# A change to a kernel

A Trainium2 kernel in Tile. Each change is traced through the code before it is run; then its result is given, and at the end why.

## The inputs

From the reference program:

~~~python
D_MODEL = 1024
BATCH = 1
SEQ = 1024
DEPTH = 2
GRID_W = 64
CTX_LEN = 256
HEAD_DIM = 64
GROUP_W = D_MODEL // 4
N_HEADS = GROUP_W // HEAD_DIM
N_KV_HEADS = N_HEADS // 2
GQ = N_HEADS // N_KV_HEADS
KV_W = N_KV_HEADS * HEAD_DIM
IN_W = 5 * GROUP_W + 2 * (GROUP_W + 2 * KV_W)
SHORT_CONV = 3
CONF_CONV = 31
WINDOW = 128
Q_BLOCK = 128
N_EXPERTS = 16
EXPERT_FF = D_MODEL
CAPACITY_FACTOR = 2
ROPE_THETA = 10000.0
EPS = 1e-6
kernel_name = "hybrid_headgroup_ec_moe_diffusion_trunk"
_drawn_inputs = setup_inputs
def setup_inputs(seed: int = 0) -> dict:
    key = jax.random.key(seed)
    ks = jax.random.split(key, 24)
    f32 = jnp.float32
    nrm = lambda k, shape, scale: jax.random.normal(k, shape, f32) * scale
    d = D_MODEL
    return {
        "x": nrm(ks[0], (BATCH, SEQ, d), 1.0),
        "c": nrm(ks[1], (BATCH, d), 1.0),
        "ctx": nrm(ks[2], (BATCH, CTX_LEN, d), 1.0),
        "c_ctx": nrm(ks[3], (d,), 1.0),
        "ada_w": nrm(ks[4], (DEPTH, d, 6 * d), 0.5 * d ** -0.5),
        "ada_b": nrm(ks[5], (DEPTH, 6 * d), 0.01),
        "norm1_g": 1.0 + nrm(ks[6], (DEPTH, d), 0.01),
        "norm2_g": 1.0 + nrm(ks[7], (DEPTH, d), 0.01),
        "w_in": nrm(ks[8], (DEPTH, d, IN_W), d ** -0.5),
        "conv_a_w": nrm(ks[9], (DEPTH, SHORT_CONV, GROUP_W), SHORT_CONV ** -0.5),
        "conv_b_w": nrm(ks[10], (DEPTH, CONF_CONV, GROUP_W), CONF_CONV ** -0.5),
        "conv_b_b": nrm(ks[11], (DEPTH, GROUP_W), 0.01),
        "conv_ln_g": 1.0 + nrm(ks[12], (DEPTH, GROUP_W), 0.01),
        "conv_ln_b": nrm(ks[13], (DEPTH, GROUP_W), 0.01),
        "sink": nrm(ks[14], (DEPTH, N_HEADS), 1.0),
        "q_norm_g": 1.0 + nrm(ks[15], (DEPTH, HEAD_DIM), 0.01),
        "k_norm_g": 1.0 + nrm(ks[16], (DEPTH, HEAD_DIM), 0.01),
        "w_out": nrm(ks[17], (DEPTH, d, d), d ** -0.5),
        "router_w": nrm(ks[18], (DEPTH, d, N_EXPERTS), d ** -0.5),
        "w_gate": nrm(ks[19], (DEPTH, N_EXPERTS, d, EXPERT_FF), d ** -0.5),
        "w_up": nrm(ks[20], (DEPTH, N_EXPERTS, d, EXPERT_FF), d ** -0.5),
        "w_down": nrm(ks[21], (DEPTH, N_EXPERTS, EXPERT_FF, d), EXPERT_FF ** -0.5),
        "final_g": 1.0 + nrm(ks[22], (d,), 0.01),
    }
def setup_inputs(seed=0):
    import zlib
    import numpy as np
    out = dict(_drawn_inputs(seed))
    spreads = {}
    factors = {'ctx': 3.51,
     'ada_b': 3.838,
     'norm1_g': 8.0,
     'norm2_g': 57.296,
     'conv_b_b': 64.0,
     'conv_ln_g': 200.0,
     'conv_ln_b': 200.0,
     'sink': 8.0,
     'q_norm_g': 64.0,
     'k_norm_g': 64.0,
     'final_g': 181.562,
     'c_ctx': 2.777,
     'conv_b_w': 3.505}
    for name, (base, spread) in spreads.items():
        noise = np.random.default_rng([zlib.crc32(name.encode()), seed]).standard_normal(out[name].shape)
        drawn = base * np.exp(spread * noise) if base else spread * noise
        out[name] = __import__('jax').numpy.asarray(drawn.astype(out[name].dtype))
    for name, factor in factors.items():
        out[name] = (out[name] * factor).astype(out[name].dtype)
    return out
~~~

## The kernel

This version passes the check below. Parts that the changes do not touch are left out, as marked.

~~~python
import itertools
from contextlib import ExitStack, nullcontext
import concourse.bass as bass
import concourse.tile as tile
from concourse import mybir
from concourse.masks import make_identity
from concourse._compat import with_exitstack
F32 = mybir.dt.float32
F32R = mybir.dt.float32r
BF = mybir.dt.bfloat16
I32 = mybir.dt.int32
U32 = mybir.dt.uint32
# ... lines 13 to 17 left out
D = 1024
S = 1024
C = 256
NE = 16
EPS = 1e-6
PUMP_A = 1
ADA1 = 2
EV = (0, 2)
XPB = 8
PR = {"S": 0, "T": 50, "V": 0, "X": 100}
# ... lines 28 to 34 stand in the diff
RA = (6, 4)
RB = 2
YB = (1, 2)
MB = ((11, 5, 5), (14, 5, 4))
NEG = -1.0e30
CPRI = 400
GRP = {"ab": 0, "ac": 256, "ah": 512, "bv": 768, "bg": 1024, "cq": 1280, "ckv": 1536, "dq": 1792, "dkv": 2048}
def bcast(ap, n, off, width):
    return bass.AP(tensor=ap.tensor, offset=ap.offset + off, ap=[[0, n], [1, width]])
class Trunk:
    def __init__(self, tc, ctx, t, out, layers=2, experts=NE):
# ... lines 46 to 49 left out
        self.cp = ctx.enter_context(tc.tile_pool(name="cp", bufs=1))
        self.dp = ctx.enter_context(tc.tile_pool(name="dp", bufs=1, space=DRAM))
# ... lines 52 to 55 left out
        self.xs = [t["x"]] + [self.dp.tile([S, D], F32, name=f"xacc{i}") for i in range(2)]
        self.xcs = [t["ctx"], self.dp.tile([C, D], F32, name="xcacc")]
        self.h2 = [self.dp.tile([S, D], F32, name=f"h2_{i}") for i in range(2)]
        self.hc2 = self.dp.tile([C, D], F32, name="hc2")
        self.cd = {g: self.dp.tile([S, 512], F32, name="spill_" + g) for g in "cd"}
# ... lines 61 to 64 left out
        self.affc = self.cp.tile([NE, C], F32, name="affc")
        self.n1T = self.cp.tile([128, 2, 8], F32, name="n1T")
        self.small_consts()
    def small_consts(self):
# ... lines 69 to 77 left out
        nc.vector.tensor_scalar(self.seg, self.seg, float(NE), 512.0, op0=OP.is_ge, op1=OP.mult)
        tmp = self.tc.tile_pool(name="tmp", bufs=1)
# ... lines 80 to 97 left out
    def split(self, src, hi, lo):
        a = self.nc.scalar.activation(hi, src, AF.Copy)
        self.mark = self.nc.vector.tensor_sub(lo, src, hi.bitcast(F32))
        return a, self.mark
# ... lines 102 to 140 left out
    def ada_bias(self, l, g, sp):
        nc = self.nc
        bias = sp.tile([128, 4, 128], F32, name="abias", bufs=1)
# ... lines 144 to 158 left out
    def ada0(self, l, stage, sp, ps, pq):
        nc, t = self.nc, self.t
        bias = self.ada_bias(l, 0, sp)
        n1T = self.n1T[:, l]
        for hf in range(2):
# ... lines 164 to 182 left out
    def ada(self, l, g, stage, kn, sp, ps):
        nc = self.nc
        bias = self.ada_bias(l, g, sp)
# ... lines 186 to 197 left out
    def norm_a(self, src, n, xp, sp, fast=False):
        nc = self.nc
        ss = sp.tile([128, n], F32, name="ss")
        xt = []
        for c in range(n):
            x = xp.tile([128, D], F32, name="xt")
# ... lines 204 to 207 left out
        rs = self.rstd(sp, ss, n, D, nc.vector if fast else nc.gpsimd)
# ... lines 209 to 215 left out
        return xt
    def norm_b(self, l, r, xt, hh, hl, sp, pt):
        nc = self.nc
        n = len(xt)
        for k in range(8):
# ... lines 221 to 223 left out
            for c in range(n):
                nc.tensor.transpose(p[:, c * 128:c * 128 + 128], xt[c][:, k * 128:k * 128 + 128], self.idn)
            w = n * 128
            f = sp.tile([128, 512], F32, name="full")
            if k % 2:
                nc.scalar.activation(f[:, :w], p[:, :w], AF.Identity, scale=mT[:, r, 1, kq:kq + 1], bias=mT[:, r, 0, kq:kq + 1])
# ... lines 230 to 233 left out
            yield k
    def load_w(self, w, c0, wh, wl):
        nc = self.nc
        r = []
        for q in range(4):
            h = wh.tile([128, 2, 256], F32R, name="wh")
            raw = wl.tile([128, 2, 256], F32, name="wr", tag="w")
            nc.sync.dma_start(raw, w[256 * q:256 * q + 256, c0:c0 + 256].rearrange("(k p) f -> p k f", p=128))
            lo = wl.tile([128, 2, 256], F32R, name="wl", tag="w")
            self.split(raw, h, lo)
            r.append((h, lo))
        return r
    def mm3(self, p, lh, ll, rh, rl, first, last):
        nc = self.nc
        nc.tensor.matmul(p, lh, rh, start=first, stop=False)
        nc.tensor.matmul(p, lh, rl, start=False, stop=False)
        self.pe_mark = nc.tensor.matmul(p, ll, rh, start=False, stop=last)
    def mm_ch(self, p, W, cb, H, k):
        wh, wl = W[k // 2]
        cs = slice(cb * 128, cb * 128 + 128)
        self.mm3(p, wh[:, k % 2, cs], wl[:, k % 2, cs], H[0][:, k], H[1][:, k], k == 0, k == 7)
    def proj_tok(self, p, W, H, c):
        cs = slice(c * 128, c * 128 + 128)
        for k in range(8):
            wh, wl = W[k // 2]
            self.mm3(p, H[0][:, k, cs], H[1][:, k, cs], wh[:, k % 2], wl[:, k % 2], k == 0, k == 7)
    def layer_front(self, l):
        nc, tc, t = self.nc, self.tc, self.t
        need = l < self.layers - 1 or self.layers == 1
        if self.layers == 1:
            need = True
        self.need = need
        XO = 15
        CO = 15 + S + 15
        UL = CO + C + 15
        UC = S + 15 + C
        with ExitStack() as outer:
# ... lines 271 to 279 stand in the diff
                wh, wl, hp = pool(st, "wh", WHB), pool(st, "wl", WLB), pool(st, "hp", 1)
                mm, pt, ps = pool(st, "mm", 4, space=PSUM), pool(st, "pt", 2, space=PSUM), pool(st, "ps", 2, space=PSUM)
                rst, ph1 = ExitStack(), ExitStack()
# ... lines 283 to 289 stand in the diff
                ready = []
                def load():
                    c0 = next(loads, None)
                    if c0 is not None:
                        ready.append(self.load_w(w, c0, wh, wl))
                adst = (adr.tile([128, 2, 512], F32, name="raw") for _ in itertools.count())
                adg = itertools.chain(*(self.ada(l, g, adst, 2, adr, ps) for g in range(1 + l, 3)))
                par = self.layer_params(l, lp)
                if l == 0:
                    self.ada_in(sp, ps)
                    X = self.norm_a(self.xs[l][0:512], 4, xp, sp)
                    def stage():
                        for z in (u.rearrange("p b f -> p (b f)"), yT[:, 0:2].rearrange("p b f -> p (b f)")):
                            yield z[:, :2048].rearrange("p (k f) -> p k f", k=4)
                        for z in ("ch", "cl"):
                            yield hp.tile([128, 8, 256], F32R, name=z).bitcast(F32).rearrange("p a b -> p (a b)").rearrange(
                                "p (k f) -> p k f", k=4)
                        for z in ("hh1", "hl1"):
                            v = hp.tile([128, 8, 512], F32R, name=z).bitcast(F32)
                            yield v[:, 0:4]
                            yield v[:, 4:8]
                    a0 = self.ada0(0, stage(), adr, ps, pt)
                    self.pump(a0, 4)
                    load()
                    self.pump(a0, 4)
                else:
                    X = self.norm_a(self.xs[l][0:512], 4, xp, sp, True)
                    with tc.issue_after(self.ld_mark.ins), tc.issue_after(self.sc_marks[0].ins), tc.issue_after(self.sc_marks[1].ins):
                        load()
                        self.pump(adg, ADA1)
                if l:
                    with tc.issue_after(self.sc_marks[0].ins), tc.issue_after(self.sc_marks[1].ins):
                        self.param_T(l, par, sp, ps)
                else:
                    self.param_T(l, par, sp, ps)
                for a0, a1 in ((0, XO), (XO + S, CO), (CO + C, UL)):
                    nc.gpsimd.memset(u[:, :, a0:a1], 0.0)
                bg = pc = None
                def take(g, cb, p, n, yo, uo, po):
                    q = p[:, :n]
                    if g == "bg":
                        nc.scalar.activation(u[:, cb, uo:uo + n], q, AF.Sigmoid)
                    elif g == "bv":
                        nc.vector.tensor_mul(u[:, cb, uo:uo + n], u[:, cb, uo:uo + n], q)
                    elif g == "ac":
                        nc.scalar.activation(pc[:, cb, po:po + n], q, AF.Copy)
                    elif g == "ah":
                        nc.vector.tensor_mul(pc[:, cb, po:po + n], pc[:, cb, po:po + n], q)
                    else:
                        nc.scalar.activation(yT[:, cb, yo:yo + n], q, AF.Copy)
                def tick(i):
                    self.pump_b(bg, PUMP_I[i])
                    with tc.issue_after(self.pe_mark.ins):
                        self.pump(adg, 1)
                XS = [(512, 512 * i, XO + 512 * i, 1 + 512 * i) for i in range(2)]
                H = [None] * 3
                hh0 = tp.tile([128, 8, 512], F32R, name="hh0")
                toks = [(0, 0, XS[0]), (1, 1, (256, S + 15, CO, 3 + S)), (2, 0, XS[1])]
                W = ready.pop(0)
                load()
                for i, r, P in toks:
                    H[i] = [hh0 if z + str(i) == "hh0" else hp.tile([128, 8, P[0]], F32R, name=z + ("0", "", "1")[i])
                            for z in (("ch", "cl") if r else ("hh", "hl"))]
                    on = need or not r
# ... lines 354 to 359 left out
                    if i < 2:
                        with ExitStack() as q:
                            if l and not i:
                                q.enter_context(tc.issue_after(self.sc_marks[0].ins))
                                q.enter_context(tc.issue_after(self.sc_marks[1].ins))
                            X = self.norm_a(*((self.xs[l][512:1024], 4) if i else (self.xcs[l], 2)), xp, sp)
                    if on:
                        for cb in range(2):
                            take("bg", cb, pp[cb], *P)
                ph1.close()
                self.tables(l, par, pool(rst, "tab", 1, side="right"))
                cdp = pool(rst, "cdp", 4, side="right")
                sp = pool(rst, "spr", 2, side="right")
                for g in order[1:]:
                    W = ready.pop(0)
                    load()
# ... lines 376 to 382 stand in the diff
                            nc.gpsimd.memset(pc[:, :, a0:a1], 0.0)
                        KV = {z: self.prep_kv(z, cdc[z], kp, pt) for z in "dc"}
                    if g[0] in "ab":
                        for i, r, P in toks:
                            if r and not need:
                                continue
                            for cb in range(2):
# ... lines 390 to 394 left out
                            if g == "ab" and i == 0:
                                Q0 = {}
                                for n, z in enumerate("dc"):
                                    Q0[0, 0, z] = [[hh0[:, 4 * n + 2 * v + w] for w in range(2)] for v in range(2)]
                                    self.prep_q(0, 0, self.load_q(z, 0, 0, kp), Q0[0, 0, z], pt, "pt")
                        if g == "bv":
                            bg = self.conv_taps(par, u, yT, UC if need else S)
# ... lines 402 to 404 left out
                    for i, r, P in toks:
                        if r:
                            if need or not q:
# ... lines 408 to 410 left out
                                nc.scalar.activation(cdc[grp][:, :, o:o + 256], p, AF.Copy)
                                if grp == "d":
                                    self.norm_ctx(par, cdc["d"], q, sp)
                                tick(0)
                            continue
                        for c in range(0, 4, 2):
                            cd = cdp.tile([128, 2, 256], F32, name="cd")
# ... lines 418 to 420 left out
                            nc.scalar.activation(cd, p, AF.Copy)
                            ch = i * 2 + c
                            dst = self.cd[grp][ch * 128:ch * 128 + 256].rearrange("(c p) f -> p c f", p=128)
                            if not q:
                                nc.gpsimd.dma_start(dst[:, :, 384:], cd[:, :, 128:])
                            rt = self.rope(par, grp, q, cd, cdp, ch, sp)
                            nc.gpsimd.dma_start(dst[:, :, o:o + rt.shape[2]], rt)
# ... lines 428 to 440 stand in the diff
                with self.tc.high_priority(-LOWP):
                    self.pump(gen, n)
            else:
                with self.tc.issue_after(self.mark.ins):
                    self.pump(gen, n)
    def pump(self, gen, n):
        for _ in range(n):
            if next(gen, None) is None:
                return
    def layer_params(self, l, lp):
        nc, t = self.nc, self.t
        par = {}
        sink = lp.tile([128, 4], F32, name="sink")
        nc.sync.dma_start(sink, bcast(t["sink"], 128, l * 4, 4))
        par["sink"] = sink
        par["pT"] = lp.tile([128, 2, 37], F32, name="pT")
        return par
    def tables(self, l, par, tp):
        nc, t = self.nc, self.t
        for n in ("cos", "sin"):
            par[n] = tp.tile([128, 8, 64], F32, name=n)
            nc.sync.dma_start(par[n], t[n].rearrange("(c p) d -> p c d", p=128))
        for n, src in (("q", "q_norm_g"), ("k", "k_norm_g")):
            gtile = tp.tile([128, 64], F32, name="g" + n)
            nc.sync.dma_start(gtile, bcast(t[src], 128, l * 64, 64))
            par["g" + n] = gtile
            for tab in ("cos", "sin"):
                x = tp.tile([128, 8, 64], F32, name=tab + "_" + n)
                nc.vector.tensor_mul(x, par[tab], gtile[:, None, :].to_broadcast([128, 8, 64]))
                par[tab + "_" + n] = x
    def param_T(self, l, par, sp, ps):
# ... lines 472 to 481 left out
        nc.vector.tensor_copy(par["pT"], p[:, :128].rearrange("p (b f) -> p b f", b=2)[:, :, :37])
    def conv_a(self, par, pc, yT, need, pool):
        nc = self.nc
        pT = par["pT"]
        for b in range(2):
            for y0, p0, n in ((0, 0, 512), (512, 512, 512), (S + 15, S + 2, C)):
                if n == C and not need:
# ... lines 489 to 491 left out
                nc.scalar.activation(a, pc[:, b, p0:p0 + n], AF.Copy, scale=pT[:, b, 34:35])
                for k in (1, 2):
                    nc.vector.scalar_tensor_tensor(a, pc[:, b, p0 + k:p0 + k + n], pT[:, b, 34 + k:35 + k], a,
                                                   op0=OP.mult, op1=OP.add)
                nc.vector.tensor_mul(yT[:, b, y0:y0 + n], yT[:, b, y0:y0 + n], a)
    def conv_taps(self, par, u, yT, n):
        nc = self.nc
        pT = par["pT"]
        for k in range(31):
            for b in range(2):
                o, x = yT[:, 2 + b, :n], u[:, b, k:k + n]
                if k == 0:
                    nc.scalar.activation(o, x, AF.Identity, scale=pT[:, b, 0:1], bias=pT[:, b, 31:32])
                else:
                    nc.vector.scalar_tensor_tensor(o, x, pT[:, b, k:k + 1], o, op0=OP.mult, op1=OP.add)
                yield 1
    def conv_ln(self, par, u, yT, n):
        nc = self.nc
        pT = par["pT"]
        a = yT[:, 2:4]
        segs = [(0, 0, 512), (512, 512, 512)]
        if n > S:
            segs.append((S + 15, S, C))
        sp, ps = self.bgp
        ss = sp.tile([128, 10], F32, name="lnss")
        nch = 8 if n == S else 10
        for a0, y0, w in segs:
            p = ps.tile([128, 512], F32, name="pb")
            for b in range(2):
                nc.tensor.matmul(p[:, :w], self.mean, a[:, b, a0:a0 + w], start=b == 0, stop=b == 1)
            sq = u
            for b in range(2):
                nc.vector.tensor_sub(a[:, b, a0:a0 + w], a[:, b, a0:a0 + w], p[:, :w])
                nc.scalar.activation(sq[:, b, a0:a0 + w], a[:, b, a0:a0 + w], AF.Square)
                yield 1
            p = ps.tile([128, 512], F32, name="pb")
            for c in range(w // 128):
                for b in range(2):
                    nc.tensor.matmul(p[:, c:c + 1], sq[:, b, a0 + c * 128:a0 + c * 128 + 128], self.mean[:, 0:1],
                                     start=b == 0, stop=b == 1)
            nc.vector.tensor_copy(ss[:, y0 // 128:(y0 + w) // 128], p[:, :w // 128])
            yield 1
        rs = self.rstd(sp, ss[:, :nch], nch, 1.0)
        yield 1
        for a0, y0, w in segs:
            p = ps.tile([128, 512], F32, name="pb")
            for c in range(w // 128):
                ch = y0 // 128 + c
                nc.tensor.matmul(p[:, c * 128:c * 128 + 128], rs[:, ch:ch + 1].to_broadcast([128, 128]), self.idn,
                                 start=True, stop=True)
# ... lines 542 to 554 stand in the diff
        sq = sq[:, :n]
        nc.scalar.activation(sq, v, AF.Square)
        ss = sp.tile([128, n], F32, name="hss")
        nc.vector.tensor_reduce(ss, sq, axis=AX.X, op=OP.add)
        return self.rstd(sp, ss, n, 64, nc.gpsimd)
    def norm_ctx(self, par, cd, q, sp):
        nc = self.nc
        n = 4 if q else 2
        o = 0 if q else 256
        g = par["gq" if q else "gk"]
        for c in range(2):
            v = cd[:, c, o:o + n * 64].rearrange("p (h d) -> p h d", d=64)
            rs = self.head_rms(v, n, sp)
            nc.vector.tensor_mul(v, v, rs[:, :, None].to_broadcast([128, n, 64]))
            nc.vector.tensor_mul(v, v, g[:, None, :].to_broadcast([128, n, 64]))
    def rope(self, par, grp, q, cd, cdp, ch, sp):
# ... lines 571 to 575 left out
        rt = cdp.tile([128, 512], F32, name="rt", tag="cd")
        xc, xs, rt = (z[:, :2 * n] for z in (xc, xs, rt))
        sfx = ""
        vs = [cd[:, c, :n].rearrange("p (h d) -> p h d", d=64) for c in range(2)]
        if grp == "d":
# ... lines 581 to 583 left out
            nc.scalar.activation(sq.rearrange("p (c h) d -> p c (h d)", c=2), cd[:, :, :n], AF.Square)
# ... lines 585 to 587 left out
            rs = self.rstd(sp, ss, 2 * h, 64, nc.gpsimd)
            for c in range(2):
                nc.vector.tensor_mul(vs[c], vs[c], rs[:, c * h:c * h + h, None].to_broadcast([128, h, 64]))
        for c in range(2):
            for z, nm in ((xc, "cos"), (xs, "sin")):
                nc.vector.tensor_mul(z[:, c * n:c * n + n].rearrange("p (h d) -> p h d", d=64), vs[c],
                                     par[nm + sfx][:, ch + c, None, :].to_broadcast([128, h, 64]))
        o, xc, xs = (z.rearrange("p (g b d) -> p g b d", b=2, d=16) for z in (rt, xc, xs))
# ... lines 596 to 602 stand in the diff
            qp = E(tc.tile_pool(name="qp", bufs=4, reuse_waits="tile"))
            ld = E(tc.tile_pool(name="ld", bufs=2, reuse_waits="tile"))
            wk = E(tc.tile_pool(name="wk", bufs=2, reuse_waits="tile"))
            pS = E(tc.tile_pool(name="pS", bufs=2, space=PSUM, reuse_waits="tile"))
            pc = E(tc.tile_pool(name="pc", bufs=1, space=PSUM, reuse_waits="tile"))
            pb = E(tc.tile_pool(name="pb", bufs=3, space=PSUM, reuse_waits="tile"))
            self.bgp = (wk, pb)
            blocks = [(h, pr) for h in range(2) for pr in range(2)]
            groups = []
            for h, pr in blocks:
                big = [[(h, pr, qb, g) for g in "dc"] for qb in range(4 * h, 4 * h + 4)]
                if self.need and h == 0:
                    for i, qb in ((1, 8), (3, 9)):
                        big[i] = big[i] + [(2, pr, qb, g) for g in "dc"]
                groups.append([(j, u[k:k + 2]) for j, u in enumerate(big) for k in range(0, len(u), 2)])
            X = {}
# ... lines 619 to 621 left out
            def prep(h, pr, g):
                if h == 2:
                    q = [[qp.tile([128, 256], F32R, name=z + "c", bufs=4) for z in ("QH", "QL")] for _ in range(2)]
                elif pr:
                    q = [[qp.tile([128, 512], F32R, name=z) for z in ("QH", "QL")] for _ in range(2)]
                else:
                    o = 0 if g == "d" else 4
                    q = [[q0[:, o + 2 * v + w] for w in range(2)] for v in range(2)]
                self.prep_q(pr, h, X.pop((h, pr, g), cdc[g]), q, pb)
                Q[h, pr, g] = q
            def score(u, rs):
                h, pr, qb, g = u
                return Unit(self, (par, g, pr, qb, (Q[h, pr, g],) + KV[g], wk, pS, pc, pb), rs)
            def value(pair):
                d, c, rs = pair
                self.attn_value((d, c), rs, yT, wk, pb)
            with tc.manual_schedule(engines={nc.tensor.engine}):
                early()
                prev = None
# ... lines 641 to 647 stand in the diff
                            prev[0].tr(9)
                            prev[1].tr(1)
                        d.score(9)
                        d.expo()
                        if prev:
                            prev[1].tr(9)
                            value(prev)
                        self.pump_b(bg, PUMP_A)
                        c.score(1)
                        d.tr(1)
                        c.score(9)
# ... lines 659 to 664 stand in the diff
                            if self.need and h == 0 and b == 0:
                                for g in "dc":
                                    prep(2, pr, g)
                            if nxt and b == 1:
                                for g in "dc":
                                    load(*nxt, g)
                            if nxt and b >= 2:
                                prep(*nxt, "dc"[b - 2])
                prev[0].tr(9)
# ... lines 674 to 683 stand in the diff
        V = kp.tile([128, 10, 128], F32, name="V")
        for t0, n in ((8, 2), (0, 4), (4, 4)):
            if t0 < 8:
                src = self.cd[grp][t0 * 128:t0 * 128 + 512].rearrange("(c p) f -> p c f", p=128)
                x = kp.tile([128, 4, 128], F32, name="ldk")
                nc.gpsimd.dma_start(x, src[:, :, 256:384])
                nc.gpsimd.dma_start(V[:, t0:t0 + 4], src[:, :, 384:512])
            else:
                x = cdc[:, :, 256:384]
                nc.scalar.activation(V[:, t0:t0 + n], cdc[:, :, 384:512], AF.Copy)
# ... lines 694 to 698 left out
            for kv in range(2):
                a, b = 64 * kv, 64 * (1 - kv)
                hi = K[a:a + 64, kv, s0:s0 + w]
                nc.scalar.activation(hi, p[a:a + 64, :w], AF.Copy)
                nc.vector.tensor_sub(K[b:b + 64, kv, s0:s0 + w], p[a:a + 64, :w], hi.bitcast(F32))
        return K, V
    def load_q(self, grp, pr, half, ld):
        x = ld.tile([128, 4, 128], F32, name="ldq")
        self.nc.sync.dma_start(x, self.cd[grp][half * 512:half * 512 + 512, pr * 128:pr * 128 + 128].rearrange("(c p) f -> p c f", p=128))
        return x
    def prep_q(self, pr, half, x, Q, pb, name="pb"):
# ... lines 710 to 717 left out
        for hh in range(2):
            QH, QL = Q[hh]
            src = p[64 * hh:64 * hh + 64, :w]
            a, b = 64 * hh, 64 * (1 - hh)
            nc.scalar.activation(QH[a:a + 64, :w], src, AF.Copy, scale=0.125)
            nc.scalar.activation(QH[b:b + 64, :w], src, AF.Copy, scale=0.125)
# ... lines 724 to 726 left out
    def attn_score(self, par, grp, kv, qb, mats, wk, pS, pc, pb, rs):
        nc = self.nc
        Q, K, V = mats
        qs = slice(qb % 4 * 128, qb % 4 * 128 + 128)
        def score(o, hh, k0, n, more=False):
            for i, q in enumerate(Q[hh]):
# ... lines 733 to 738 left out
        Ps = [wk.tile([128, S + C if grp == "d" else 642], F32, name="P" + grp, bufs=3 if grp == "d" else 2) for _ in range(2)]
        if grp == "d":
# ... lines 741 to 755 left out
            for hh in range(2):
                m = nmc[:, hh:hh + 1]
                if nb:
# ... lines 759 to 762 left out
                    nc.scalar.activation(Ps[hh][:, C:], sx[hh], AF.Exp, bias=m, accum_out=sums[:, hh, 1:2])
                self.ex_mark = nc.scalar.activation(Ps[hh][:, :C], sc[:, hh], AF.Exp, bias=m, accum_out=sums[:, hh, 0:1])
        else:
            n = C + nb * 128
            ns = 2
            sx = [None, None]
            for hh in range(2):
                sx[hh] = pS.tile([128, S], F32, name="Sl", tag="Sx")
                score(sx[hh][:, :C], hh, S, C)
                for b0 in range(0, nb, 2):
                    w = min(2, nb - b0)
                    ms = [(b - b0, self.mlo if x0 + b < qb else self.mhi) for b in range(b0, b0 + w) if x0 + b != qb]
                    o = sx[hh][:, C + b0 * 128:C + (b0 + w) * 128]
# ... lines 776 to 778 left out
                yield None
            yield 1
            for hh in range(2):
                sk = slice(2 * kv + hh, 2 * kv + hh + 1)
                nc.vector.tensor_copy(sx[hh][:, n:n + 1], par["sink"][:, sk])
                self.mark = nc.vector.tensor_reduce(nm[hh], sx[hh][:, :n + 1], axis=AX.X, op=OP.max, negate=True)
                self.ex_mark = nc.scalar.activation(Ps[hh][:, :n + 1], sx[hh][:, :n + 1], AF.Exp, bias=nm[hh], accum_out=sums[:, hh, 0:1])
# ... lines 786 to 789 left out
        nc.gpsimd.tensor_copy(rs, sums[:, :, 0:1].to_broadcast([128, 2, 64]))
        yield Ps, kb
    def attn_tr(self, par, grp, kv, qb, mats, wk, pS, pc, pb, out, PT):
# ... lines 793 to 797 left out
        for g0 in range(0, 2 * nk, 4):
# ... lines 799 to 807 left out
            yield None
    def attn_value(self, units, rs, yT, wk, pb):
        nc = self.nc
        po = pb.tile([128, 2, 2, 128], F32, name="pb")
        for u in units:
            par, grp, kv, qb, (Q, K, V), *_ = u.a
            z, kb = int(grp == "d"), u.out[1]
            nk = len(kb)
            for i, b in enumerate(kb):
                for hh in range(2):
                    nc.tensor.matmul(po[64 * hh:64 * hh + 64, z, 0], V[:, b, kv * 64:kv * 64 + 64], u.PT[:, hh * nk + i],
# ... lines 819 to 829 stand in the diff
        return rt
    def load_cols(self, l, yp):
        nc, m = self.nc, self.mods[l]
        cols = yp.tile([40, 128], F32, name="cols")
        nc.gpsimd.memset(cols, 0.0)
        nc.sync.dma_start(cols[32:40], self.t["norm2_g"][l].rearrange("(k p) -> k p", p=128))
# ... lines 836 to 849 stand in the diff
            xp = E(tc.tile_pool(name="xp", bufs=5, reuse_waits="tile"))
# ... lines 851 to 868 stand in the diff
            streams = [(self.xs[l], self.xs[l + 1], self.h2[l], 8, 0)]
            if self.need:
                streams.append((self.xcs[0], self.xcs[1], self.hc2, 2, S))
            p = ps.tile([128, 512], F32, name="sm")
            nc.tensor.transpose(p[:, :40], cols, self.idn[:40, :40])
            cT = bp.tile([128, 5, 8], F32, name="cT")
            nc.vector.tensor_copy(cT, p[:, :40].rearrange("p (a k) -> p a k", k=8))
            bc, lg, Rs, shR = [], [], [], []
            for r in range(len(streams)):
                z = bp.tile([128, 8, 32], F32, name=f"Rs{r}")
                nc.vector.scalar_tensor_tensor(cT[:, 2 * r + 1], cT[:, 2 * r + 1], 1.0, cT[:, 4], op0=OP.add, op1=OP.mult)
                nc.vector.tensor_mul(z, R, cT[:, 2 * r + 1, :, None].to_broadcast([128, 8, 32]))
                Rs.append(z)
                p = ps.tile([128, 512], F32, name="sm")
                for k in range(8):
                    nc.tensor.matmul(p[:, :NE], cT[:, 2 * r, k:k + 1].to_broadcast([128, 128]), R[:, k, :NE],
# ... lines 885 to 887 left out
                shR.append(z)
# ... lines 889 to 893 left out
                bc.append(v)
                lg.append(bp.tile([128, 8, NE], F32, name=f"lg{r}"))
            def mmg(r, cs, res):
                src, dst, h2d, n, y0 = streams[r]
                ve = nc.gpsimd if r else nc.vector
                ss = wk.tile([128, 4], F32, name="ss", bufs=4)
                xt = []
                Y = []
                for c in cs:
                    yh = wk.tile([128, 8, 128], F32R, name="yh")
                    yl = wk.tile([128, 8, 128], F32R, name="yl")
                    for j, (yy, g) in enumerate(((yab, 15 if r else 0), (ycd, 0))):
# ... lines 906 to 914 stand in the diff
                    nc.sync.dma_start(x, src[c * 128:c * 128 + 128])
                    for hf in range(2):
# ... lines 917 to 923 stand in the diff
                        ve.tensor_tensor(x[:, sl], x[:, sl], tm, op=OP.add)
                        yield 1
                    nc.gpsimd.dma_start(dst[c * 128:c * 128 + 128], x)
                    jk = wk.tile([128, D], BF, name="junk", bufs=1)
                    nc.scalar.activation(jk, x, AF.Square, accum_out=ss[:, i:i + 1])
                    xt.append(x)
                res.extend([r, cs, ss, xt])
            def mm(r, cs):
                res = []
                self.pump(mmg(r, cs, res), 100)
                return res
            def norm(r, c, x, rs, h2d, off=False):
                ve = nc.gpsimd if r or off else nc.vector
                h = hp.tile([128, D], F32, name="h2t", tag="h2t")
                if r or off:
                    nc.scalar.activation(h, x, AF.Copy, scale=rs)
                    ve.tensor_tensor(h, h, bc[r]["sc2"], op=OP.mult)
                else:
                    ve.scalar_tensor_tensor(h, x, rs, bc[r]["sc2"], op0=OP.mult, op1=OP.mult)
                ve.tensor_tensor(h, h, bc[r]["sh2"], op=OP.add)
                nc.gpsimd.dma_start(h2d[c * 128:c * 128 + 128], h)
            def fin(r, cs, ss, xt, late=False):
                src, dst, h2d, n, y0 = streams[r]
                ve = nc.gpsimd if r else nc.vector
                rs = self.rstd(wk, ss[:, :len(cs)], len(cs), D, ve)
                for i, c in enumerate(cs):
                    hT = wk.tile([128, 8, 128], F32, name="h2T", bufs=1)
                    for b in range(2):
                        p = pt.tile([128, 4, 128], F32, name="pt")
                        for j in range(4):
                            nc.tensor.transpose(p[:, j], xt[i][:, (4 * b + j) * 128:(4 * b + j + 1) * 128], self.idn)
                        if late and b:
# ... lines 956 to 960 left out
                        for j in range(4):
                            nc.tensor.matmul(pl[32 * j:32 * j + 32, :128], Rs[r][:, 2 * j + k], hT[:, 2 * j + k],
                                             start=k == 0, stop=k == 1)
                    lt = wk.tile([128, 128], F32, name="lt")
                    nc.vector.tensor_copy(lt, pl[:, :128])
                    last = nc.tensor.matmul(pl[:, 128:128 + NE], lt, self.fold, start=True, stop=True)
                    nc.vector.scalar_tensor_tensor(lg[r][:, c if r else c % 4 * 2 + c // 4], pl[:, 128:128 + NE], rs[:, i:i + 1], shR[r], op0=OP.mult, op1=OP.add)
# ... lines 968 to 979 stand in the diff
            last, hn = fin(*prev, True)
            if self.need:
                c0 = []
                g = mmg(1, (0,), c0)
                with tc.issue_after(last.ins):
                    self.pump(g, CV)
            ex = self.smax(lg[0], wk)
            mk = self.aff_t(aff, lg[0], range(4), ps)
            with tc.issue_after(mk.ins), tc.issue_after(ex.ins):
                hn()
            self.topk_x(l, aff, wk, ps)
            if self.need:
                with tc.issue_after(self.tr_mark.ins):
                    self.pump(g, 9)
# ... lines 994 to 1062 left out
    def moe(self, l):
        nc, tc, t = self.nc, self.tc, self.t
        CTX = self.need
# ... lines 1066 to 1069 left out
        with ExitStack() as st:
            E = st.enter_context
            raw = _Ring([(E(tc.tile_pool(name=f"raw{i}", bufs=n, reuse_waits="tile")), n)
                         for i, n in enumerate((RA[l], MB[l][0] - RA[l]))])
            whp = E(tc.tile_pool(name="wh", bufs=MB[l][1], reuse_waits="tile"))
            wlp = E(tc.tile_pool(name="wl", bufs=MB[l][2], reuse_waits="tile"))
            wk = E(tc.tile_pool(name="wk", bufs=2, reuse_waits="tile"))
            wc = E(tc.tile_pool(name="wc", bufs=2, reuse_waits="tile"))
            mp = E(tc.tile_pool(name="mp", bufs=1, reuse_waits="tile"))
            psc = E(tc.tile_pool(name="psc", bufs=2, space=PSUM, reuse_waits="tile"))
            pst = E(tc.tile_pool(name="pst", bufs=2, space=PSUM, reuse_waits="tile"))
            psm = E(tc.tile_pool(name="psm", bufs=4, space=PSUM, reuse_waits="tile"))
# ... lines 1082 to 1121 left out
            def wsplit(x, q):
                if isinstance(x, list):
                    x, q = x[q // 2], 0
                wh = whp.tile([128, 2, 512], F32R, name="wh")
                wl = wlp.tile([128, 2, 512], F32R, name="wl")
                self.split(x[:, q:q + 2], wh, wl)
                return wh, wl
            def mm(rt, xh, xl, p):
                for h in range(2):
                    for kk in range(2):
                        x = rt[2 * h + kk]
                        for q in range(0, 4, 2):
                            wh, wl = wsplit(x, q)
                            for k in range(2):
                                K = kk * 4 + q + k
# ... lines 1137 to 1193 left out
            def silu(e, X):
                ext = {EXT[0]: [half(wk, "hh", 1), half(wk, "hl", 1)]} if e == 1 and not CTX else {}
                rt = loadw(t["w_gate"][l, e], 4 if e == 1 and CTX else 0, ext)
# ... lines 1197 to 1204 left out
            def up(e, X, h, hc):
                rt = hs if e == 0 and not CTX else loadw(t["w_up"][l, e], LATE if e == 0 and CTX else 0)
# ... lines 1207 to 1212 left out
                if CTX:
                    late = (rt, X[2], hc)
# ... lines 1215 to 1217 left out
            def down(e, h, hc, late, xg=None, rt=None):
# ... lines 1219 to 1221 left out
                rt, p = rt or loadw(t["w_down"][l, e], 0, ext), two()
# ... lines 1223 to 1230 left out
                if xg is not None:
                    nc.vector.tensor_add(ssg[0][:, 0:1], ssg[0][:, 0:1], ssg[0][:, 1:2])
                    rs = self.rstd(mp, ssg[0][:, 0:1], 1, D)
# ... lines 1234 to 1255 left out
            X = gather(0, x)
# ... lines 1257 to 1262 left out
            with tc.issue_after(self.tk_mark.ins):
                H = silu(0, X)
            for e in range(n):
                if e + 1 < n:
                    x = fetch(e + 1)
                late = up(e, X, *H)
# ... lines 1269 to 1288 left out
                if e + 1 < n:
                    X = gather(e + 1, x)
                    H2 = silu(e + 1, X)
                down(e, *H, late, xg, rd)
                if e + 1 < n:
                    H = H2
            self.pump(nxt, 100)
    def final(self, rows, fg, sp, jk):
        nc = self.nc
        for c, x in enumerate(rows):
# ... lines 1299 to 1301 left out
            rs = self.rstd(sp, ss, 2, D, nc.gpsimd if c % 2 else nc.vector)
# ... lines 1303 to 1331 left out
    def tile(self, *a, **k):
        return next(self.seq).tile(*a, **k)
# ... lines 1334 to 1336 left out
    def tile(self, shape, dt, name=None, bufs=None):
        return self.pool.tile(shape, dt, name={"sm": "pc"}.get(name, name))
# ... lines 1339 to 1357 left out
def kernel(**inputs):
# ... lines 1359 to 1372 left out
    for i, (shape, dtype) in enumerate(_OUTS):
        dt = _mybir.dt.from_np(_np.dtype(dtype))
        outs.append(nc.dram_tensor(f"out_{i}_dram", shape, dt, kind="ExternalOutput").ap())
# ... lines 1376 to 1381 left out
~~~

## The check

Each version is built for the chip and then run in the instruction-level simulator with its race detector on. The run must end, and the outputs must be finite and agree with the reference within bounds. A version can fail by a data race, a semaphore race, a deadlock, NaN or inf, wrong values, a read of memory that it has not written, or a refusal by the build. The simulator fills memory that was never written with NaN and refuses most reads of bytes that still belong to an earlier tile. Tile gives a tile its slot at its first write; tiles of one tag take their slots in the order in which the code first writes them, while other ready work may be reordered; a deadlock over slots is found when the kernel is built.

## Change 1, to the kernel above

~~~diff
--- before.py
+++ after.py
@@ -28,7 +28,6 @@
 LOWP = 0
 PUMP_I = (2, 1)
 WHB, WLB = 6, 8
-WOB = 6
 CV = 1
 LATE = 2
 EXT = (0, 2, 3)
@@ -271,9 +270,9 @@
             E = outer.enter_context
             lp = E(tc.tile_pool(name="lp", bufs=1))
             yT = lp.tile([128, 4, S + 15 + C], F32, name="yab")
-            tst = ExitStack()
+            tst, kst = ExitStack(), ExitStack()
             tp = tst.enter_context(tc.tile_pool(name="tp", bufs=1, side="right"))
-            cdc = {g: tp.tile([128, 2, 512], F32, name="cdc" + g) for g in "cd"}
+            cdc = {g: tp.tile([128, 2, 512], F32, name="cdc" + g, tag="cdc" + g) for g in "cd"}
             with ExitStack() as st:
                 def pool(stack, name, bufs, **kw):
                     return stack.enter_context(tc.tile_pool(name=name, bufs=bufs, reuse_waits="tile", **kw))
@@ -283,7 +282,7 @@
                 adr = pool(rst, "adr", 2, side="right")
                 sp = pool(ph1, "sp", 2, side="right")
                 xp = pool(ph1, "xp", XPB, side="right")
-                u = tp.tile([128, 2, UL], F32, name="u")
+                u = tp.tile([128, 2, UL], F32, name="u", tag="u")
                 w = t["w_in"][l]
                 order = ("bg", "bv", "dkv", "dq", "ckv", "cq", "ac", "ah", "ab")
                 loads = iter([GRP[g] for g in order])
@@ -376,7 +375,7 @@
                     if g == "ac":
                         self.pump(adg, 100)
                         rst.close()
-                        kp = pool(tst, "kp", 2, side="right")
+                        kp = pool(kst, "kp", 2, side="right")
                         pcp = pool(st, "pc", 1)
                         pc = pcp.tile([128, 2, S + C + 4], F32, name="pc")
                         for a0, a1 in ((0, 1), (1 + S, 3 + S), (3 + S + C, 4 + S + C)):
@@ -428,13 +427,28 @@
                             tick(0)
                 self.conv_a(par, pc, yT, need, pcp)
             yp = outer.enter_context(tc.tile_pool(name="yp", bufs=1, reuse_waits="tile"))
-            wr = outer.enter_context(tc.tile_pool(name="wr", bufs=4, reuse_waits="tile"))
+            wr = outer.enter_context(tc.tile_pool(name="wr", bufs=1, reuse_waits="tile"))
             ycd = yp.tile([128, 4, S + C], F32, name="ycd")
-            wo = []
-            act = self.attention(l, par, yT, ycd, cdc, KV, Q0, hh0, itertools.chain(bg, self.conv_ln(par, u, yT, UC if need else S)),
-                           lambda: wo.extend([self.load_cols(l, yp)] + [self.load_wo(l, wr, g) for g in range(4)]))
+            wo, wh, wl = [], [], []
+            def wsplit(i, wp=None):
+                if i < 4:
+                    hi = hh0[:, 2 * i:2 * i + 2]
+                elif i < 6:
+                    hi = tp.tile([128, 2, 512], F32R, name="woh", tag="cdc" + "cd"[i - 4])
+                else:
+                    if i == 6:
+                        self.uw = tp.tile([128, 2, UL], F32R, name="woh", tag="u")
+                    hi = self.uw[:, i - 6, :1024].rearrange("p (k f) -> p k f", k=2)
+                wh.append(hi)
+                n = (4, 0, 1, 2, 8, 3, 5, 6)[i]
+                wl.append((wp if n > 4 else wr).tile([128, 2, 512], F32R, name="wol", tag=f"w{n}"))
+                self.split(wo[1 + i], wh[i], wl[i])
+            self.attention(l, par, yT, ycd, cdc, KV, Q0, hh0, itertools.chain(bg, self.conv_ln(par, u, yT, UC if need else S),
+                                                                                     self.conv_act(par, yT, UC if need else S)),
+                           lambda: wo.extend([self.load_cols(l, yp)] + [self.load_wo(l, wr, g) for g in range(4)]), wsplit)
+            kst.close()
+            self.out_proj(l, yT, ycd, wo, wr, wsplit, wh, wl)
             tst.close()
-            self.out_proj(l, yT, ycd, wo[1:], wr, act, wo[0])
     def pump_b(self, gen, n):
         if gen:
             if LOWP:
@@ -542,13 +556,14 @@
             for b in range(2):
                 nc.vector.tensor_mul(a[:, b, a0:a0 + w], a[:, b, a0:a0 + w], p[:, :w])
             yield 1
-    def conv_act(self, par, yT, need):
+    def conv_act(self, par, yT, n):
         pT = par["pT"]
-        for a0, w in [(0, 512), (512, 512)] + ([(S + 15, C)] if need else []):
+        yield 1
+        with self.tc.high_priority(500):
             for b in range(2):
-                v = yT[:, 2 + b, a0:a0 + w]
-                self.si_mark = self.nc.scalar.activation(v, v, AF.Silu, scale=pT[:, b, 32:33], bias=pT[:, b, 33:34])
-            yield 1
+                v = yT[:, 2 + b, :n]
+                self.nc.scalar.activation(v, v, AF.Silu, scale=pT[:, b, 32:33], bias=pT[:, b, 33:34])
+        yield 1
     def head_rms(self, v, n, sp):
         nc = self.nc
         sq = sp.tile([128, 6, 64], F32, name="hsq", bufs=1)
@@ -596,7 +611,7 @@
         for b in range(2):
             self.mark = nc.vector.tensor_add(o[:, :, b], xc[:, :, b], xs[:, :, 1 - b])
         return rt.rearrange("p (c f) -> p c f", c=2)
-    def attention(self, l, par, yab, yT, cdc, KV, Q, q0, bg, early):
+    def attention(self, l, par, yab, yT, cdc, KV, Q, q0, bg, early, wsplit):
         nc, tc = self.nc, self.tc
         with ExitStack() as st:
             E = st.enter_context
@@ -641,7 +656,7 @@
                 for i, units in enumerate(groups):
                     nxt = blocks[i + 1] if i + 1 < len(blocks) else None
                     for j, (b, (ud, uc)) in enumerate(units):
-                        rs = wk.tile([128, 2, 2, 64], F32, name="rsum", bufs=3)
+                        rs = wk.tile([128, 2, 2, 64], F32, name="rsum", bufs=2)
                         d, c = score(ud, rs[:, 1]), score(uc, rs[:, 0])
                         d.score(2)
                         if prev:
@@ -659,6 +674,8 @@
                         c.expo()
                         d.tr(2)
                         prev = (d, c, rs)
+                        if i == len(groups) - 1:
+                            wsplit(j)
                         self.pump_b(bg, PUMP_A)
                         h, pr = blocks[i]
                         if ud[0] < 2:
@@ -674,10 +691,6 @@
                 prev[1].tr(9, True)
                 value(prev)
             self.pump(bg, 1000)
-            act = self.conv_act(par, yab, self.need)
-            with tc.issue_after(self.ex_mark.ins):
-                self.pump(act, 1)
-        return act
     def prep_kv(self, grp, cdc, kp, pt):
         nc = self.nc
         K = kp.tile([128, 2, S + C], F32R, name="K")
@@ -819,11 +832,11 @@
                                      start=i == 0, stop=i == nk - 1)
         for z in range(2):
             nc.tensor.transpose(po[:, z, 1], rs[:, z].rearrange("p h d -> p (h d)"), self.idn)
-        rb = wk.tile([128, 2, 128], F32, name="rb")
+        rb = wk.tile([128, 2, 128], F32, name="rb", bufs=1)
         nc.scalar.activation(rb, po[:, :, 1], AF.Copy)
         self.mark = nc.vector.tensor_mul(yT[:, kv:kv + 3:2, qb * 128:qb * 128 + 128], po[:, :, 0], rb)
     def load_wo(self, l, pool, i):
-        rt = pool.tile([128, 2, 512], F32, name="wr", tag="w")
+        rt = pool.tile([128, 2, 512], F32, name="wr", tag=f"w{(0, 1, 2, 3, 3, 5, 6, 7)[i]}")
         h, q = i // 4, i % 4
         self.nc.sync.dma_start(rt, self.t["w_out"][l][256 * q:256 * q + 256, 512 * h:512 * h + 512].rearrange(
             "(k p) f -> p k f", p=128))
@@ -836,14 +849,15 @@
         for r in range(2 if self.need else 1):
             nc.sync.dma_start(cols[16 * r:16 * r + 16], bass.AP(tensor=m.tensor, offset=m.offset + r * 6 * D + 3 * D,
                                                                 ap=[[128, 16], [1, 128]]))
-        return cols
-    def out_proj(self, l, yab, ycd, wo, wr, act, cols):
+        R = yp.tile([128, 8, 32], F32, name="R")
+        nc.gpsimd.memset(R, 0.0)
+        nc.sync.dma_start(R[:, :, :NE], self.t["router_w"][l].rearrange("(k p) e -> p k e", p=128))
+        return cols, R
+    def out_proj(self, l, yab, ycd, wo, wr, wsplit, wh, wl):
         nc, tc, t = self.nc, self.tc, self.t
         with ExitStack() as st:
             E = st.enter_context
-            whp = E(tc.tile_pool(name="woh", bufs=1, reuse_waits="tile"))
-            wp = E(tc.tile_pool(name="wp", bufs=WOB - 3, reuse_waits="tile"))
-            wlp = E(tc.tile_pool(name="wol", bufs=3, reuse_waits="tile"))
+            wp = E(tc.tile_pool(name="wp", bufs=1, reuse_waits="tile"))
             bp = E(tc.tile_pool(name="bp", bufs=1, reuse_waits="tile"))
             wk = E(tc.tile_pool(name="wk", bufs=2, reuse_waits="tile"))
             hp = E(tc.tile_pool(name="hp", bufs=2, reuse_waits="tile"))
@@ -851,18 +865,9 @@
             po = E(tc.tile_pool(name="po", bufs=4, space=PSUM, reuse_waits="tile"))
             pt = E(tc.tile_pool(name="pt", bufs=2, space=PSUM, reuse_waits="tile"))
             ps = E(tc.tile_pool(name="ps", bufs=2, space=PSUM, reuse_waits="tile"))
-            wh = whp.tile([128, 8, 2, 512], F32R, name="woh")
-            wl = []
-            def w_split(i0, i1):
-                for i in range(i0, i1):
-                    if i + 4 < 8:
-                        wo.append(self.load_wo(l, wp, i + 4))
-                    wl.append((wlp if i < 3 else wp if i < 4 else wr).tile([128, 2, 512], F32R, name="wol", tag="w"))
-                    self.split(wo[i], wh[:, i], wl[i])
-            w_split(0, 4)
-            R = xp.tile([128, 8, 32], F32, name="R", tag="xt")
-            nc.vector.memset(R, 0.0)
-            nc.sync.dma_start(R[:, :, :NE], t["router_w"][l].rearrange("(k p) e -> p k e", p=128))
+            cols, R = wo[0]
+            wo += [self.load_wo(l, wr if i == 4 else wp, i) for i in range(4, 8)]
+            late = [4, 5, 6, 7]
             n2 = hp.tile([128, D], F32, name="n2", tag="h2t")
             nc.sync.dma_start(n2, bcast(t["norm2_g"], 128, l * D, D))
             m = self.mods[l]
@@ -906,9 +911,9 @@
                         q = y0 + g + c * 128
                         mk = self.split(yy[:, :, q:q + 128], yh[:, 4 * j:4 * j + 4], yl[:, 4 * j:4 * j + 4])
                     Y.append((yh, yl))
-                if len(wl) < 8:
-                    with tc.issue_after(mk[0].ins), tc.issue_after(mk[1].ins):
-                        w_split(4, 8)
+                with tc.issue_after(mk[0].ins), tc.issue_after(mk[1].ins):
+                    while late:
+                        wsplit(late.pop(0), wp)
                 for i, c in enumerate(cs):
                     yh, yl = Y[i]
                     x = xp.tile([128, D], F32, name="xt", tag="xt")
@@ -917,7 +922,7 @@
                         p = po.tile([128, 512], F32, name="po")
                         sl = slice(hf * 512, hf * 512 + 512)
                         for k in range(8):
-                            self.mm3(p, yh[:, k], yl[:, k], wh[:, 4 * hf + k // 2, k % 2], wl[4 * hf + k // 2][:, k % 2],
+                            self.mm3(p, yh[:, k], yl[:, k], wh[4 * hf + k // 2][:, k % 2], wl[4 * hf + k // 2].bitcast(F32R)[:, k % 2],
                                      k == 0, k == 7)
                         tm = wk.tile([128, 512], F32, name="tm")
                         nc.vector.tensor_mul(tm, p, bc[r]["g1"][:, sl])
@@ -968,12 +973,10 @@
                     if not late:
                         norm(r, c, xt[i], rs[:, i:i + 1], h2d)
                 return last, lambda: norm(r, cs[0], xt[0], rs[:, 0:1], h2d, True)
-            prev, act_mark = None, self.si_mark
+            prev = None
             aff = wk.tile([2 * NE, 512], F32, name="aff", bufs=1)
             for cs in ((0, 1), (2, 3), (4, 5), (6,), (7,)):
                 cur = mm(0, cs)
-                with tc.issue_after(act_mark.ins):
-                    self.pump(act, 1)
                 if prev:
                     fin(*prev)
                 prev = cur
~~~

### Trace

1. Hunks in order.
   - `WOB` removed.
   - `kst` added; `cdc` and `u` get explicit tags `cdcc`, `cdcd`, `u`.
   - `kp` moves from `tst` to `kst`.
   - `wr` goes to bufs=1 with numbered tags. New `wsplit` puts high halves in `hh0`, the cdc slots and the `u` slot. `tst.close()` now follows `out_proj`.
   - `conv_act` joins the background chain with width `n`.
   - `rsum` goes 3→2 bufs and `rb` 2→1. `wsplit(j)` runs in the last group; the trailing `act` code is removed.
   - `load_wo` gets per-index tags; `load_cols` also returns `R`.
   - `out_proj`: `woh`/`wol` pools removed, late splits 4..7 go through `wsplit`, matmul operands are re-indexed, `act` pumps removed.

2. Trip count of `wsplit(j)`. The last block is (1,1). `self.need and h == 0` is false there, so `big` holds four lists of two units, and `range(0, len(u), 2)` gives one entry each. So j = 0,1,2,3 in both layers, and `wh`, `wl` get entries 0..3. `late = [4, 5, 6, 7]` supplies the rest. Each `append` lands at index i, as `self.split(wo[1 + i], wh[i], wl[i])` needs.

3. Index of `wo`. `early()` extends it by `[self.load_cols(l, yp)]` plus raws 0..3, so raw i is `wo[1+i]`. `out_proj` appends raws 4..7 at 5..8. `cols, R = wo[0]` unpacks the pair. Consistent.

4. Does the high half in `hh0` overwrite live Q? `prep` uses `q0` views only for `pr` = 0; `pr` = 1 takes `qp`, and h = 2 takes its own `qp` tiles. At i=0 the last reader of `hh0` is the score of the last (1,0) unit. Both `d.score(9)` and `c.score(9)` of that unit were written before the last group began, and `prev` needs only its transposes and values. `hh0[:, 2i:2i+2]` is [128,2,512], covering planes 0..7 for i=0..3. These are accesses to one live tile, so the WAR edge on the scores is drawn by the tile history.

5. Low-half slots, run by hand. Raws 0..3 take `wr` w0,w1,w2,w3.
   - i=0: low half in w4, fresh.
   - i=1: w0, freed by split 0.
   - i=2: w1, freed by split 1.
   - i=3: w2, freed by split 2.
   - raw 4: `wr` w3, freed by split 3, which is written before it.
   - raws 5,6,7: `wp` w5,w6,w7.
   - i=4: n=8, `wp` w8, fresh.
   - i=5: n=3, `wr` w3, freed by split 4.
   - i=6: n=5, `wp` w5, freed by split 5.
   - i=7: n=6, `wp` w6, freed by split 6.

   No tag takes a second tile before its earlier tile's last reader is written, so no slot cycle forms. With `wp=None` the values n = 4,0,1,2 all choose `wr`.

6. The cdc slots. `woh` at i=4,5 is [128,2,512] with 4-byte elements, the same 4096 bytes per partition as `cdc`. The readers of `cdc` are `norm_ctx`, `prep_kv` and `X.pop((h, pr, g), cdc[g])` with h = 2, all written by the h = 0 groups. Nothing reads it in `out_proj`.

7. The `u` slot. UL = 1054+256+15 = 1325. `self.uw` has the same shape as `u`; rows 0 and 1, `:1024`, become [128,2,512]. Is `u` still in use? `conv_ln` writes and reads `sq = u`, and `self.pump(bg, 1000)` drains the chain before `attention` returns. `wsplit(6)` comes later, so the new first write waits for the old tile's accessors.

8. Silu. The chain is taps, `conv_ln`, then `conv_act`, so the activations follow the last `tensor_mul` of `conv_ln` on `a` and depend on it. Its opening `yield 1` is truthy-safe for `pump`, and no yield lies inside `high_priority`. With need, n = UC = 1295, including columns 1024..1038. Are those written? `conv_taps` uses `yT[:, 2 + b, :n]` with the same n, and its largest read is u column 1294+30 = 1324, inside UL. Gap columns of `u` are memset. They hold finite convolution values of modest size and nobody consumes their Silu. Without need n = 1024. `out_proj` reads `yab` only after the chain is written; the split depends on Silu by data. Removing `act_mark` loses only ordering hints.

9. `self.mark` after `wsplit`. `pump_b` orders background vector work after the low-half subtraction. That subtraction needs its ScalarE copy, a raw load and older scores. None needs later background work, so the PE manual order cannot close a cycle.

10. `rsum` with two slots. In trip j, `d.expo()` comes before `value(prev)`, so rs(j) is first written while rs(j-1) is unread. It needs rs(j-2) free; `value` for j-2 was written in trip j-1, before trip j starts. Two slots suffice. `rb` is written by the copy and read by the following `tensor_mul` within one `attn_value`; one slot only serialises.

11. `R` in `yp`. GpSimd memset on SBUF, then a DMA over `:NE`; the overlap orders them. Columns 16..31 keep zeros, as `Rs` reads all 32. The shape matches the old one.

12. Matmul operands. `wh[4 * hf + k // 2][:, k % 2]` is [128,512] for all three storage kinds, F32R written through `split`. `.bitcast(F32R)` on an F32R tile keeps width and type. 512 fp32 columns fit one PSUM bank.

13. Pool nesting. Right side: `tp`, then `rst` pools closed, then `kp` under `kst`, closed before `tp`. Left-side pools are independent. `kp` tiles (K, V) have no reader after `attention`.

14. Space in `out_proj`, bytes per partition. Old: 32768 + 3·4096 + 3·4096 + 4·4096 = 73728. New: `tp` 8192+10600+16384 = 35176, `wr` 20480, `wp` 16384, `R` 1024, total 73064. Slightly smaller.

15. Space in `attention`: `wr` +4096, `R` +1024, `rsum` −1024, `rb` −1024, net +3072. The PT tiles and constants are left out, so the total cannot be formed. The visible part (`tp` 35176, K/V and loads 38912, `yab` about 21000, `yp` 22016, `wr` 20480, `qp` 24576, `ld` 4096, P tiles 20496, `rsum` and `rb` 3072) is near 190000 of about 212992. The room left for the hidden tiles is limited; this stays an open risk.

16. Late splits under `issue_after(mk...)`. The first `mmg` writes both `yh`/`yl` pairs (two bufs) first, then the splits, then the matmuls. The raw loads are issued outside the block. No cycle; later calls find `late` empty.

17. Weighing. No ordering, indexing or slot fault follows from the printed lines. The riskiest new access is the high-half write into `hh0` during the last group, closed by `elif pr:` giving that block `qp` tiles and by the tracked WAR on the earlier scores. The remaining doubt is SBUF space in `attention`, a build refusal if it occurs. The forecast is a pass.

Verdict before the run: it passes the check (chance of passing: 79 in 100).

### Result

The version passed the check. It also gave the right result on a Trainium2 chip.

## Why change 1 passed

A near version deadlocked:

~~~text
DeadlockException: Deadlock detected!
Tile xt_7252 (needed by I-7253, InstDMACopy from kernel.py::919) is waiting for a slot of tag 'xt' (without tag= or offset=, a tile's tag is its name) of pool 'xp' (bufs=5); all of that tag's slots are held by xt_6840, xt_6901, xt_6975, xt_7036, xt_7191.
Tile wol_6830 (needed by I-6832, InstTensorTensor from kernel.py::99) is waiting for a slot of tag 'w' of pool 'wp' (bufs=4); all of that tag's slots are held by wol_6826, wr_6755, wr_6757, wr_6759.
[cut]
~~~

From that version to this one:

~~~diff
--- before.py
+++ after.py
@@ -428,8 +428,8 @@
                 self.conv_a(par, pc, yT, need, pcp)
             yp = outer.enter_context(tc.tile_pool(name="yp", bufs=1, reuse_waits="tile"))
-            wr = outer.enter_context(tc.tile_pool(name="wr", bufs=5, reuse_waits="tile"))
+            wr = outer.enter_context(tc.tile_pool(name="wr", bufs=1, reuse_waits="tile"))
             ycd = yp.tile([128, 4, S + C], F32, name="ycd")
             wo, wh, wl = [], [], []
-            def wsplit(i, pool=wr):
+            def wsplit(i, wp=None):
                 if i < 4:
                     hi = hh0[:, 2 * i:2 * i + 2]
@@ -441,5 +441,6 @@
                     hi = self.uw[:, i - 6, :1024].rearrange("p (k f) -> p k f", k=2)
                 wh.append(hi)
-                wl.append(pool.tile([128, 2, 512], F32R, name="wol", tag="w"))
+                n = (4, 0, 1, 2, 8, 3, 5, 6)[i]
+                wl.append((wp if n > 4 else wr).tile([128, 2, 512], F32R, name="wol", tag=f"w{n}"))
                 self.split(wo[1 + i], wh[i], wl[i])
             self.attention(l, par, yT, ycd, cdc, KV, Q0, hh0, itertools.chain(bg, self.conv_ln(par, u, yT, UC if need else S),
@@ -836,5 +837,5 @@
         self.mark = nc.vector.tensor_mul(yT[:, kv:kv + 3:2, qb * 128:qb * 128 + 128], po[:, :, 0], rb)
     def load_wo(self, l, pool, i):
-        rt = pool.tile([128, 2, 512], F32, name="wr", tag="w")
+        rt = pool.tile([128, 2, 512], F32, name="wr", tag=f"w{(0, 1, 2, 3, 3, 5, 6, 7)[i]}")
         h, q = i // 4, i % 4
         self.nc.sync.dma_start(rt, self.t["w_out"][l][256 * q:256 * q + 256, 512 * h:512 * h + 512].rearrange(
@@ -857,5 +858,5 @@
         with ExitStack() as st:
             E = st.enter_context
-            wp = E(tc.tile_pool(name="wp", bufs=4, reuse_waits="tile"))
+            wp = E(tc.tile_pool(name="wp", bufs=1, reuse_waits="tile"))
             bp = E(tc.tile_pool(name="bp", bufs=1, reuse_waits="tile"))
             wk = E(tc.tile_pool(name="wk", bufs=2, reuse_waits="tile"))
~~~

The risky place is where the low halves of the late splits find room. In the near version `wp` had `bufs=4` with one tag `w`. Raws 5, 6 and 7 took three slots and the low half of split 4 the fourth, so the low half of split 5 had none. The message shows this state: `wol_6830` waits while `wol_6826, wr_6755, wr_6757, wr_6759` hold all four. Matching these ids to splits 4 and 5 and raws 5 to 7 is likely, not printed. Split 5 must write its low half before raw 5 can be released, so the wait closes on itself. The slot raw 4 vacates lies in `wr`, out of reach. The `xt` wait is likely a consequence, since the matmuls need the missing halves.

Here `n = (4, 0, 1, 2, 8, 3, 5, 6)[i]` with `(wp if n > 4 else wr)` sends split 5's low half to w3 of `wr`, which split 4 has just finished reading as raw 4. Splits 6 and 7 then take w5 and w6, left by raws 5 and 6. In the kernel before the change, raws 0 to 3 left all four `wr` slots free for low halves 4 to 7. The rule, a tile waits while its tag's slots are held, comes from the message and the check's text.

The trace in hindsight. Step 5 decided it: its slot walk gives each low half a fresh slot or one whose raw an earlier split has already read, and split 5 gets w3 after split 4. Recounting the eight indices gives the same slots. The sums recompute to 73728 and 73064 bytes in step 14, and to +3072 and 189544 of about 212992 in step 15. Step 15 left the SBUF room in `attention` open because the PT tiles and constants are left out; the accepted build settles that they fit. The separate chip run, reported as right, also covers the new storage of the high halves and the longer Silu span.

To carry over. When raw tiles and the halves split from them share slots across two pools, list for each split which slot its output takes and which earlier split freed it. A slot that only its own source would free, or a free one in the other pool, does not help.
